# A change to a kernel

A Trainium2 kernel in raw Bass. Each change is traced through the code before it is run; then its result is given, and at the end why.

## The inputs

From the reference program:

~~~python
D_MODEL = 1024
BATCH = 1
SEQ = 256
DEPTH = 1
PLE_DIM = 256
MOBA_HEADS = 8
MOBA_HEAD_DIM = 64
MOBA_BLOCK = 256
MOBA_TOPK = 3
MOBA_Q_CHUNK = 32
ROPE_THETA = 500000.0
PARTIAL_ROT = MOBA_HEAD_DIM // 4
MOBA_W = MOBA_HEADS * MOBA_HEAD_DIM
MLA_HEADS = 8
MLA_Q_LORA = 512
MLA_KV_LORA = 256
MLA_NOPE = 64
MLA_ROPE = 32
MLA_V = 64
MLA_QK = MLA_NOPE + MLA_ROPE
MLA_ROPE_THETA = 10000.0
ATTN_Q_BLOCK = 128
PEER_HEADS = 8
PEER_N_KEYS = 128
PEER_N_EXPERTS = PEER_N_KEYS * PEER_N_KEYS
PEER_KEY_DIM = 256
PEER_TOPK = 16
PEER_TOKEN_CHUNK = 128
N_BRANCH = 2
IN_SPLITS = [MOBA_W, 2 * MOBA_W, 3 * MOBA_W, 3 * MOBA_W + MLA_Q_LORA,
             3 * MOBA_W + MLA_Q_LORA + MLA_KV_LORA,
             3 * MOBA_W + MLA_Q_LORA + MLA_KV_LORA + MLA_ROPE,
             3 * MOBA_W + MLA_Q_LORA + MLA_KV_LORA + MLA_ROPE + D_MODEL]
IN_COLS = 3 * MOBA_W + MLA_Q_LORA + MLA_KV_LORA + MLA_ROPE + N_BRANCH * D_MODEL
DEEPNORM_ALPHA = (2.0 * DEPTH) ** 0.25
NEG_INF = -1e30
def setup_inputs(seed: int = 0) -> dict:
    key = jax.random.key(seed)
    ks = jax.random.split(key, 24)
    f32 = jnp.float32
    L, D = DEPTH, D_MODEL
    def nrm(k, shape, scale):
        return jax.random.normal(k, shape, f32) * scale
    return {
        "x": nrm(ks[0], (BATCH, SEQ, D), 1.0),
        "p": nrm(ks[1], (DEPTH, BATCH, SEQ, PLE_DIM), 1.0),
        "w_in": nrm(ks[2], (L, D, IN_COLS), D ** -0.5),
        "b_gates": nrm(ks[3], (L, N_BRANCH, D), 0.02),
        "mla_q_norm": 1.0 + nrm(ks[4], (L, MLA_Q_LORA), 0.02),
        "w_q_up": nrm(ks[5], (L, MLA_Q_LORA, MLA_HEADS * MLA_QK), MLA_Q_LORA ** -0.5),
        "mla_kv_norm": 1.0 + nrm(ks[6], (L, MLA_KV_LORA), 0.02),
        "w_kv_up": nrm(ks[7], (L, MLA_KV_LORA, MLA_HEADS * (MLA_NOPE + MLA_V)), MLA_KV_LORA ** -0.5),
        "w_branch_moba": nrm(ks[8], (L, MOBA_W, D), MOBA_W ** -0.5),
        "w_branch_mla": nrm(ks[9], (L, MLA_HEADS * MLA_V, D), (MLA_HEADS * MLA_V) ** -0.5),
        "w_out": nrm(ks[10], (L, D, D), D ** -0.5 * DEEPNORM_BETA),
        "ln1_g": 1.0 + nrm(ks[11], (L, D), 0.02),
        "ln1_b": nrm(ks[12], (L, D), 0.02),
        "peer_w_q": nrm(ks[13], (L, D, PEER_HEADS * PEER_KEY_DIM), D ** -0.5),
        "peer_sub_keys": nrm(ks[14], (L, PEER_HEADS, 2, PEER_N_KEYS, PEER_KEY_DIM // 2), (PEER_KEY_DIM // 2) ** -0.5),
        "peer_u": nrm(ks[15], (L, PEER_N_EXPERTS, D), D ** -0.5),
        "peer_v": nrm(ks[16], (L, PEER_N_EXPERTS, D), DEEPNORM_BETA),
        "w_ple_proj": nrm(ks[17], (L, PLE_DIM, D), PLE_DIM ** -0.5 * DEEPNORM_BETA),
        "w_ple_gate": nrm(ks[18], (L, D, D), D ** -0.5),
        "b_ple_gate": nrm(ks[19], (L, D), 0.02),
        "ln2_g": 1.0 + nrm(ks[20], (L, D), 0.02),
        "ln2_b": nrm(ks[21], (L, D), 0.02),
    }
def setup_inputs(seed=0):
    import zlib
    import numpy as np
    out = dict(_drawn_inputs(seed))
    spreads = {}
    factors = {'b_gates': 8.0,
     'mla_q_norm': 7.383,
     'mla_kv_norm': 5.68,
     'b_ple_gate': 30.446,
     'ln2_g': 8.792,
     'ln2_b': 8.126}
    for name, (base, spread) in spreads.items():
        noise = np.random.default_rng([zlib.crc32(name.encode()), seed]).standard_normal(out[name].shape)
        drawn = base * np.exp(spread * noise) if base else spread * noise
        out[name] = __import__('jax').numpy.asarray(drawn.astype(out[name].dtype))
    for name, factor in factors.items():
        out[name] = (out[name] * factor).astype(out[name].dtype)
    return out
~~~

## The kernel

This version passes the check below. Parts that the changes do not touch are left out, as marked.

~~~python
from contextlib import ExitStack
import numpy as np
import concourse.bass as bass
from concourse import mybir
P = 128
D = 1024
T = 256
NT = T // P
KD = D // P
H = 8
DH = 64
ROT = DH // 4
QLORA, KVLORA, ROPE = 512, 256, 32
DQK = DH + ROPE
W = H * DH
Q0, K0, V0, CQ0, CKV0, KR0 = 0, W, 2 * W, 3 * W, 3 * W + QLORA, 3 * W + QLORA + KVLORA
TOK = KR0 + ROPE
IN_COLS = TOK + 2 * D
CHUNK = 256
PH = 8
NK = 128
DKH = 128
HP = 2 * PH
TK = 16
SLOTS = PH * TK
PLE = 256
OHT = 8
HEADS_AHEAD = 3
SIMS_AFTER = {3: 0, 8: 1, 12: 2}
BLOCKS = 4
FIRST = 4
SCORES_AHEAD = HEADS_AHEAD + 1
SLOTS_P = HEADS_AHEAD + 1
AHEAD = 24
AHEAD_LOW = 20
ALPHA = 2.0 ** 0.25
LN_EPS, RMS_EPS = 1e-5, 1e-6
NEG = -1e30
LOWEST = -3.0e38
# ... lines 40 to 43 left out
ALU = mybir.AluOpType
ACT = mybir.ActivationFunctionType
AX_X = mybir.AxisListType.X
C_ID, C_MASK, C_IOTA, C_ROPE = 0, P, P + T, 2 * P + T
ROPE_W = 2 * ROT + 2 * ROPE
C_COLS = C_ROPE + NT * ROPE_W
B_GATE, B_QN, B_KVN = 0, 2 * KD, 2 * KD + QLORA // P
B_COLS = B_KVN + KVLORA // P
KB = 1024
class Banks:
    def __init__(self, ctx, nc, psum, order):
        self.psum = psum
        self.full = [ctx.enter_context(nc.semaphore(f"bank_full{b}")) for b in range(8)]
        self.drained = [ctx.enter_context(nc.semaphore(f"bank_drained{b}")) for b in range(8)]
        self.order = order
        self.at = {name: g for g, name in enumerate(order)}
    def fill(self, pe, name):
        g = self.at[name]
        if g >= 8:
            pe.wait_ge(self.drained[g % 8], g // 8)
        return self.psum[g % 8]
    def filled(self, name, last):
        last.then_inc(self.full[self.at[name] % 8], 1)
    def read(self, eng, name):
        g = self.at[name]
        eng.wait_ge(self.full[g % 8], g // 8 + 1)
        return self.psum[g % 8]
    def drain(self, name, last):
        last.then_inc(self.drained[self.at[name] % 8], 1)
    def await_drained(self, eng, name):
        g = self.at[name]
        eng.wait_ge(self.drained[g % 8], g // 8 + 1)
class Steps:
    def __init__(self, ctx, nc, name):
        self.sem = ctx.enter_context(nc.semaphore(name))
        self.n = 0
    def done(self, ins):
        ins.then_inc(self.sem, 1)
        self.n += 1
    def wait(self, eng):
        eng.wait_ge(self.sem, self.n)
def over(eng, lo, hi, step, unroll=4):
    rounds = (hi - lo) // unroll
    if rounds:
        with eng.Fori(0, rounds) as i:
            for r in range(unroll):
                step(i * unroll + (lo + r), lo + r)
    for b in range(lo + rounds * unroll, hi):
        step(b, b)
# ... lines 93 to 120 left out
def memory(nc):
    m = {}
    base = -(-nc.sbuf_base // 32) * 32
    def put(name, shape, off, dt=F32):
        size = int(np.prod(shape[1:])) * (2 if dt == BF16 else 4)
        m[name] = nc.alloc_sbuf_tensor_at(name, shape, dt, offset=base + off)
        return off + -(-size // 32) * 32
# ... lines 128 to 166 left out
    assert base + o <= nc.sbuf_usable_end, o
    put("G", [P, NK, T], 0)
    o = put("subk", [P, HP, NK], 8 * KB)
    o = put("pqT", [P, HP, T], o)
    o = put("sims", [P, NT, HP, NK], o)
    o = put("sims2", [P, 4, NK], o)
    assert o <= 64 * KB, o
    o = put("b_hi", [P, 4, KD, P], 64 * KB, F32R)
    o = put("b_lo", [P, 4, KD, P], o, F32R)
    o = put("b_raw", [P, BLOCKS, KD, P], 112 * KB)
    assert o <= 128 * KB, o
    put("ahead", [P, AHEAD_LOW, T], 128 * KB)
    put("ahead_high", [P, AHEAD - AHEAD_LOW, T], 172 * KB)
    o = put("cand", [P, 2, TK * TK], 148 * KB)
    o = put("cand2", [P, 2, TK * TK], o)
# ... lines 182 to 193 left out
    o = put("pstat", [P, 2, NT, PH], o)
    o = put("oh1_plain", [P, 2, NK, OHT], 148 * KB, BF16)
    assert o == 152 * KB, o
    o = put("gateT", [P, T], o)
    o = put("keys", [P, 2, T], o, BF16)
    o = put("iota_t", [P, NK, OHT], o, BF16)
    o = put("oh1", [P, 2, OHT, NK], o)
    o = put("oh2", [P, 2, OHT, NK], o)
    assert o <= 172 * KB, o
    put("oh2_plain", [P, 2, NK, OHT], 192 * KB, BF16)
    o = put("u_raw", [P, 2, KD, P], 128 * KB)
    o = put("u_hi", [P, 2, KD, P], o, F32R)
# ... lines 206 to 215 left out
    assert o <= 196 * KB, o
    put("v_deep", [P, 2, D], 0)
    o = put("w_g_raw", [P, KD, D], 0)
    o = put("w_g_hi", [P, KD, D], o, F32R)
# ... lines 220 to 232 left out
def made_ahead(m, b):
    if isinstance(b, int) and b >= AHEAD_LOW:
        return m["ahead_high"][:, b - AHEAD_LOW, :]
    return m["ahead"][:, bass.ds(b, 1), :].rearrange("p o t -> p (o t)")
def rope(nc, dve, steps, src, dst, tmp, table, heads, rot, last):
    half = rot // 2
    cos = table[:, 0:rot].unsqueeze(1).to_broadcast([P, heads, rot])
    sin = table[:, rot:2 * rot].unsqueeze(1).to_broadcast([P, heads, rot])
    a, b = tmp
    steps.done(nc.vector.tensor_tensor(a, src, cos, ALU.mult))
    steps.done(nc.vector.tensor_tensor(b[:, :, 0:half], src[:, :, half:rot], sin[:, :, 0:half], ALU.mult))
    steps.done(nc.vector.tensor_tensor(b[:, :, half:rot], src[:, :, 0:half], sin[:, :, half:rot], ALU.mult))
    steps.wait(dve)
    last.done(nc.vector.tensor_tensor(dst, a, b, ALU.add))
    last.wait(dve)
def half_stats(nc, steps, st, z, c):
    steps.done(nc.vector.bn_stats(st[:, 6 * c:6 * c + 6], z[:, c * 512:(c + 1) * 512]))
# ... lines 250 to 264 left out
PAIRS = [(n, c) for n in range(NT) for c in range(2)]
HALVES = (slice(0, KD // 2), slice(KD // 2, KD))
QUP = ((0, 5 * DQK), (5 * DQK, H * DQK))
W_STARTS = list(range(0, KR0, CHUNK)) + list(range(TOK, IN_COLS, CHUNK))
W_WIDTHS = [CHUNK] * (KR0 // CHUNK - 1) + [CHUNK + ROPE] + [CHUNK] * (2 * D // CHUNK)
TOK_CHUNKS = KR0 // CHUNK
GPC = CHUNK // P
CQ_CHUNK = CQ0 // CHUNK
def front(nc, io, m, bank, block_in):
# ... lines 274 to 281 left out
    with ExitStack() as ctx:
        def sem(name):
            return ctx.enter_context(nc.semaphore(name))
# ... lines 285 to 310 left out
        def _(sp):
            xT = io["xT"].rearrange("(k p) t -> p k t", p=P)
            w_in = io["w_in"].rearrange("(k p) c -> p k c", p=P)
            for i, half in enumerate(HALVES):
                sp.dma_start(m["xT"][:, half], xT[:, half]).then_inc(x_in[i], 16)
                sp.dma_start(m["w_raw"][:, 0, half, 0:CHUNK], w_in[:, half, 0:CHUNK]).then_inc(w_first_in[i], 16)
            for c in range(n_chunks):
                if c == 2:
                    sp.wait_ge(w_first_ok, 2)
                if c > 2:
                    sp.wait_ge(w_ok, c - 2)
                a, w = W_STARTS[c], W_WIDTHS[c]
                if c:
                    sp.dma_start(m["w_raw"][:, c % 2, :, 0:w], w_in[:, :, a:a + w]).then_inc(w_in_sem[c % 2], 16)
                if c == 1:
                    sp.dma_start(m["consts"][:], io["consts"]).then_inc(c_in, 16)
                    sp.dma_start(m["cols"][:], io["cols"]).then_inc(b_in, 16)
                if 4 <= c < 4 + QLORA // P:
                    k = c - 4
                    sp.dma_start(m["w_q_up"][:, k, :], io["w_q_up"][k * P:(k + 1) * P, :]).then_inc(wq_in, 16)
                if 11 <= c < 11 + KVLORA // P:
                    k = c - 11
                    sp.dma_start(m["w_kv_up"][:, k, :], io["w_kv_up"][k * P:(k + 1) * P, :]).then_inc(wkv_in, 16)
            for b, w in enumerate(("w_branch_moba", "w_branch_mla")):
                sp.dma_start(m["w_br"][:, b], io[w].rearrange("(k p) c -> p k c", p=P)).then_inc(wb_in, 16)
            for j in (13, 15):
                bank.read(sp, ("gate", j))
            sp.dma_start(m["w_out"][:], io["w_out"].rearrange("(k p) c -> p k c", p=P)).then_inc(wo_in, 16)
            sp.dma_start(m["x_tok"][:], io["x"].rearrange("(n p) d -> p n d", p=P)).then_inc(xt_in, 16)
            sp.dma_start(m["ln1"][:, 0, :], io["ln1_g"].partition_broadcast(P)).then_inc(ln_in, 16)
            sp.dma_start(m["ln1"][:, 1, :], io["ln1_b"].partition_broadcast(P)).then_inc(ln_in, 16)
            bank.read(sp, ("br", KD - 1))
            for b in range(FIRST + BLOCKS):
                if b >= BLOCKS:
                    sp.wait_ge(b_first_ok, b - BLOCKS + 1)
                sp.dma_start(m["b_raw"][:, b % BLOCKS], io["peer_wqT"][b]).then_inc(block_in[b % BLOCKS], 16)
        @block.tensor
        def _(pe):
            def split_matmul(out, w, x, k, last):
                nc.tensor.matmul(out, w[0], x[0], start=(k == 0), stop=False)
                nc.tensor.matmul(out, w[0], x[1], start=False, stop=False)
                return nc.tensor.matmul(out, w[1], x[0], start=False, stop=last)
            def gate(j):
                c = TOK_CHUNKS + j // GPC
                if j % GPC == 0:
                    pe.wait_ge(w_ok, c)
                ps = bank.fill(pe, ("gate", j))
                cols = slice(j % GPC * P, (j % GPC + 1) * P)
                for k in range(KD):
                    last = split_matmul(ps[:, 0:T], [m[w][:, c % 2, k, cols] for w in ("wi_hi", "wi_lo")],
                                        [m[x][:, k, :] for x in ("x_hi", "x_lo")], k, k == KD - 1)
                bank.filled(("gate", j), last)
            def turn(name, blocks, width=P):
                ps = bank.fill(pe, name)
                for i, b in enumerate(blocks):
                    last = nc.tensor.transpose(ps[0:width, i * P:(i + 1) * P], b, ident)
                bank.filled(name, last)
# ... lines 368 to 409 left out
            KK = KVLORA // P
# ... lines 411 to 432 left out
            def operands(h):
                if h < H:
                    r = slice(DH * (h % 2), DH * (h % 2) + DH)
                    return m["qT"][r, h // 2, :], m["kT"][r, h // 2, :]
                return m["qmT"][0:DQK, h - H, :], m["kmT"][0:DQK, h - H, :]
# ... lines 438 to 453 left out
                bank.filled(("S", h), nc.tensor.matmul(ps[:, P:P + T], q[:, P:T], k[:, :], start=True, stop=True))
            def values(h):
                bank.await_drained(pe, ("PT", h))
                v = (lambda n: tok[:, n, V0 + h * DH:V0 + (h + 1) * DH]) if h < H else \
                    (lambda n: m["vm"][:, n, (h - H) * DH:(h - H + 1) * DH])
                pT = m["probsT"][:, h % HEADS_AHEAD]
                ps = bank.fill(pe, ("Y", h))
                nc.tensor.matmul(ps[0:DH, 0:P], v(0), pT[:, 0, :], start=True, stop=True)
                nc.tensor.matmul(ps[0:DH, P:T], v(0), pT[:, 1, :], start=True, stop=False)
                last = nc.tensor.matmul(ps[0:DH, P:T], v(1), pT[:, 2, :], start=False, stop=True)
                bank.filled(("Y", h), last)
# ... lines 465 to 475 left out
            for c in range(KD):
                pe.wait_ge(wb_ok, c + 1)
                ps = bank.fill(pe, ("br", c))
                for b in range(2):
                    K = W // P
# ... lines 481 to 499 left out
        def _(act):
            def copy_out(name, dst, src):
                bank.drain(name, nc.scalar.activation(dst, src(bank.read(act, name)), ACT.Copy))
            def w_hi(c):
                act.wait_ge(w_in_sem[c % 2], 16 * ((c + 1) // 2))
                if c >= 2:
                    used = c - 2
                    bank.read(act, ("tok", used, NT - 1) if used < TOK_CHUNKS
                              else ("gate", GPC * (used - TOK_CHUNKS) + GPC - 1))
                w = W_WIDTHS[c]
                nc.scalar.activation(m["wi_hi"][:, c % 2, :, 0:w], m["w_raw"][:, c % 2, :, 0:w],
                                     ACT.Copy).then_inc(w_hi_ok, 1)
# ... lines 512 to 517 left out
            for c in range(TOK_CHUNKS):
                a, w = W_STARTS[c], W_WIDTHS[c]
                for n in range(NT):
                    copy_out(("tok", c, n), tok[:, n, a:a + w], lambda ps: ps[:, 0:w])
                w_hi(c + 2)
            squares = m["scratch"]
# ... lines 524 to 535 left out
            def gate(j):
                ps = bank.read(act, ("gate", j))
                bank.drain(("gate", j), nc.scalar.activation(m["sigT"][:, j // KD, j % KD, :], ps[:, 0:T], ACT.Sigmoid,
                                                             bias=m["cols"][:, B_GATE + j:B_GATE + j + 1]))
                c = TOK_CHUNKS + j // GPC + 2
                if j % GPC == GPC - 1 and c < n_chunks:
                    w_hi(c)
            for j in range(8):
                gate(j)
            copy_out(("krT",), m["kmT"][DH:DQK, :, :], lambda ps: ps[0:ROPE, 0:T].unsqueeze(1).to_broadcast([ROPE, H, T]))
            for j in range(8, 12):
                gate(j)
# ... lines 548 to 550 left out
            for n in range(NT):
                for c, (a, b) in enumerate(QUP):
                    copy_out(("qup", n, c), m["qm"][:, n, a:b], lambda ps: ps[:, 0:b - a])
            for g in range(H // 2):
                copy_out(("knT", g), m["kmT"][0:DH, 2 * g:2 * g + 2, :],
                         lambda ps: ps[0:DH, :].rearrange("p (e t) -> p e t", e=2))
            for n in range(NT):
                copy_out(("vm", n), m["vm"][:, n, :], lambda ps: ps[:, 0:W])
            for j in range(12, 16):
                gate(j)
            for n in range(NT):
                for c in range(2):
                    copy_out(("qmT", n, c), m["qmT"][0:DQK, 4 * c:4 * c + 4, n * P:(n + 1) * P],
                             lambda ps: ps[0:DQK, :].rearrange("p (h t) -> p h t", h=4))
            def expo(h):
                act.wait_ge(nmax.sem, h + 1)
                for n in range(NT):
                    w = (n + 1) * P
                    pr = m["probs"][:, h % SLOTS_P, n, 0:w]
                    last = nc.scalar.activation(pr, pr, ACT.Exp, bias=nmx[:, 2 * h + n:2 * h + n + 1],
                                                accum_out=den[:, 2 * h + n:2 * h + n + 1])
                last.then_inc(exped, 1)
            def y_hi(h):
                ps = bank.read(act, ("Y", h))
                r = slice(DH * (h % 2), DH * (h % 2) + DH)
                nc.scalar.activation(m["yT_hi"][r, h // H, h % H // 2, :], ps[0:DH, 0:T], ACT.Copy).then_inc(y_hi_ok, 1)
            def wb_hi(c):
                if c == 0:
                    act.wait_ge(wb_in, 32)
                    bank.read(act, ("S", 2 * H - 1))
                if c >= 2:
                    bank.read(act, ("br", c - 2))
                nc.scalar.activation(m["wb_hi"][:, c % 2].rearrange("p (b k) e -> p b k e", b=2),
                                     m["w_br"][:, :, :, c * P:(c + 1) * P], ACT.Copy).then_inc(wb_hi_ok, 1)
            expo(0)
            expo(1)
            for h in range(2 * H):
# ... lines 588 to 593 left out
                if h >= HEADS_AHEAD:
                    bank.read(act, ("Y", h - HEADS_AHEAD))
                copy_out(("PT", h), m["probsT"][:, h % HEADS_AHEAD].rearrange("p a b -> p (a b)"), lambda ps: ps[:, 0:3 * P])
            y_hi(2 * H - 2)
            y_hi(2 * H - 1)
# ... lines 599 to 615 left out
            def table(n, rot):
                o = C_ROPE + n * ROPE_W + (0 if rot == ROT else 2 * ROT)
                return m["consts"][:, o:o + 2 * rot]
            def temps(heads, rot):
                return [x[:, 0:heads * rot].rearrange("p (h d) -> p h d", d=rot) for x in tmp]
            def w_lo(c):
                dve.wait_ge(w_hi_ok, c)
                w = W_WIDTHS[c]
                nc.vector.tensor_tensor(m["wi_lo"][:, c % 2, :, 0:w], m["w_raw"][:, c % 2, :, 0:w],
                                        m["wi_hi"][:, c % 2, :, 0:w].bitcast(F32), ALU.subtract).then_inc(w_ok, 1)
# ... lines 626 to 696 left out
            def normalise(h):
                dve.wait_ge(exped, h + 1)
                dv.done(nc.vector.reciprocal(rden[:, 2 * h:2 * h + 2], den[:, 2 * h:2 * h + 2]))
                dv.wait(dve)
                for n in range(NT):
                    pr = m["probs"][:, h % SLOTS_P, n, 0:(n + 1) * P]
                    last = nc.vector.tensor_scalar(pr, pr, rden[:, 2 * h + n:2 * h + n + 1], None, ALU.mult)
                probs_ok.done(last)
            def keep_y(h):
                ps = bank.read(dve, ("Y", h))
                r = slice(DH * (h % 2), DH * (h % 2) + DH)
                dve.wait_ge(y_hi_ok, h + 1)
                bank.drain(("Y", h), nc.vector.tensor_tensor(
                    m[f"yT_lo{h // H}"][r, h % H // 2, :], ps[0:DH, 0:T],
                    m["yT_hi"][r, h // H, h % H // 2, :].bitcast(F32), ALU.subtract))
            def wb_lo(c):
                dve.wait_ge(wb_hi_ok, c + 1)
                nc.vector.tensor_tensor(m["wb_lo"][:, c % 2].rearrange("p (b k) e -> p b k e", b=2),
                                        m["w_br"][:, :, :, c * P:(c + 1) * P],
                                        m["wb_hi"][:, c % 2].bitcast(F32).rearrange("p (b k) e -> p b k e", b=2),
                                        ALU.subtract).then_inc(wb_ok, 1)
# ... lines 718 to 765 left out
def split_product(nc, out, w_hi, w_lo, x_hi, x_lo):
    for k in range(KD):
        nc.tensor.matmul(out, w_hi[:, k, :], x_hi[:, k, :], start=(k == 0), stop=False)
        nc.tensor.matmul(out, w_hi[:, k, :], x_lo[:, k, :], start=False, stop=False)
        last = nc.tensor.matmul(out, w_lo[:, k, :], x_hi[:, k, :], start=False, stop=(k == KD - 1))
    return last
def route(nc, io, m, bank, b_in, v_in):
    consts = m["consts"]
    ident, iota = consts[:, C_ID:C_ID + P], consts[:, C_IOTA:C_IOTA + NK]
    iota16 = consts[:, C_IOTA:C_IOTA + TK]
    GT = 4
    RINGS = 2
    RAW, RING = BLOCKS, 4
    BODY = RINGS * OHT
    BANKS = BODY // GT
    with ExitStack() as ctx:
        def sem(name):
            return ctx.enter_context(nc.semaphore(name))
# ... lines 784 to 800 left out
        def _(sp):
            def load(src, base):
                def step(b, s):
                    sp.wait_ge(b_ok, b + base + 1)
                    sp.dma_start(m["b_raw"][:, s % RAW], src[bass.ds(b, 1)].rearrange("o p k e -> (o p) k e")
                                 ).then_inc(b_in[s % RAW], 16)
                return step
            sp.dma_start(m["subk"][:], io["subkT"].rearrange("h d n -> d h n")).then_inc(subk_in, 16)
            over(sp, FIRST + RAW, HP, load(io["peer_wqT"], 0))
            over(sp, 0, AHEAD, load(io["uT"], HP))
            sp.wait_ge(oh1_ok, T // OHT + RINGS)
            sp.dma_start(m["v_raw"][:, 0], io["v"][0]).then_inc(v_in[0], 16)
        @block.gpsimd
        def _(pool):
            def split_lo(b, s):
                pool.wait_ge(b_hi_ok, b + 1)
                pool.wait_ge(b_done, b + 1)
                nc.gpsimd.tensor_tensor(m["b_lo"][:, s % RING], m["b_raw"][:, s % RAW],
                                        m["b_hi"][:, s % RING].bitcast(F32), ALU.subtract).then_inc(b_ok, 1)
            over(pool, FIRST, HP + AHEAD, split_lo)
        @block.tensor
        def _(pe):
            def product(b, s, out):
                if not (isinstance(b, int) and b < FIRST):
                    pe.wait_ge(b_ok, b + 1 + RAW)
                return split_product(nc, out, m["b_hi"][:, s % RING], m["b_lo"][:, s % RING], m["h_hi"], m["h_lo"])
            def similarities(c):
                if c == 0:
                    pe.wait_ge(subk_in, 16)
                for i in range(4):
                    bank.await_drained(pe, ("pq", 4 * c + i))
                for n in range(NT):
                    ps = bank.fill(pe, ("sim", n, c))
                    for i in range(4):
                        hp = 4 * c + i
                        last = nc.tensor.matmul(ps[:, i * NK:(i + 1) * NK], m["pqT"][:, hp, n * P:(n + 1) * P],
                                                m["subk"][:, hp, :], start=True, stop=True)
                    bank.filled(("sim", n, c), last)
            for hp in range(HP):
                bank.filled(("pq", hp), product(hp, hp, bank.fill(pe, ("pq", hp))[:, 0:T]))
                if hp in SIMS_AFTER:
                    similarities(SIMS_AFTER[hp])
            similarities(3)
            spare = [len(bank.order) + n for n in range(2)]
            for n in range(2):
                name = bank.order[spare[n] - 8]
                bank.await_drained(pe, name)
            def activations(b, s):
                pe.wait_ge(a_gelu, b + 1)
                product(b + HP, s, bank.psum[spare[s % 2] % 8][:, 0:T]).then_inc(b_done, 1)
            over(pe, 0, AHEAD, activations)
            pe.wait_ge(a_gelu, AHEAD + 2)
            for w in range(3):
                if w < 2:
                    pe.wait_ge(keys_ok.sem, 2)
                else:
                    pe.wait_ge(slot_ok.sem, 1)
                ps = bank.fill(pe, ("slotT", w))
                for n in range(NT):
                    last = nc.tensor.transpose(ps[:, n * P:(n + 1) * P], m["slot"][:, w, n, :], ident)
                bank.filled(("slotT", w), last)
            for w in range(3):
                bank.await_drained(pe, ("slotT", w))
            with pe.Fori(0, T // BODY) as i:
                for g in range(BANKS):
                    pe.wait_ge(g_free, i * BANKS + g + 1)
                    slot, t0 = g * GT // OHT, g * GT % OHT
                    if t0 == 0:
                        pe.wait_ge(oh1_ok, i * RINGS + RINGS + slot + 1)
                        pe.wait_ge(oh_ready, i * RINGS + RINGS + slot + 1)
                    for j in range(GT):
                        last = nc.tensor.matmul(bank.psum[g][:, j * NK:(j + 1) * NK], m["oh2"][:, slot, t0 + j, :],
                                                m["oh1"][:, slot, t0 + j, :], start=True, stop=True)
                    last.then_inc(g_full, 1)
        @block.scalar
        def _(act):
            act.sem_inc(b_hi_ok, FIRST)
            act.sem_inc(b_ok, RAW + FIRST)
            act.sem_inc(b_done, RING)
            act.sem_inc(a_gelu, 2)
            def split_hi(b, s):
                act.wait_ge(b_in[s % RAW], b * 4 + (16 - 4 * (s % RAW)))
                act.wait_ge(b_done, b + 1)
                nc.scalar.activation(m["b_hi"][:, s % RING], m["b_raw"][:, s % RAW], ACT.Copy).then_inc(b_hi_ok, 1)
            def keep_sims(c):
                for n in range(NT):
                    ps = bank.read(act, ("sim", n, c))
                    bank.drain(("sim", n, c), nc.scalar.activation(
                        m["sims"][:, n, 4 * c:4 * c + 4, :], ps[:, :].rearrange("p (i k) -> p i k", k=NK), ACT.Copy))
            LEAD = FIRST - 1
            for hp in range(HP):
                if hp:
                    split_hi(hp + LEAD, hp + LEAD)
                ps = bank.read(act, ("pq", hp))
                act.sem_inc(b_done, 1)
                bank.drain(("pq", hp), nc.scalar.activation(m["pqT"][:, hp, :], ps[:, 0:T], ACT.Copy))
                if hp in SIMS_AFTER:
                    keep_sims(SIMS_AFTER[hp])
            keep_sims(3)
            def gelu(b, s):
                act.wait_ge(b_done, b + HP + 1 + RING)
                nc.scalar.activation(made_ahead(m, b),
                                     bank.psum[(len(bank.order) + s % 2) % 8][:, 0:T],
                                     ACT.Gelu).then_inc(a_gelu, 1)
            over(act, 0, AHEAD - LEAD, lambda b, s: (split_hi(b + HP + LEAD, s + LEAD), gelu(b, s)))
            for b in range(AHEAD - LEAD, AHEAD):
                gelu(b, b)
            nc.scalar.activation(m["small"][:, 156:157], ident[:, 0:1], ACT.Exp)
            act.wait_ge(exp_in.sem, 1)
            nc.scalar.activation(m["ex"][:], m["ex"][:], ACT.Exp).then_inc(exp_ok, 1)
            for w in range(3):
                bank.await_drained(act, ("slotT", w))
            act.sem_inc(g_free, BANKS)
            act.sem_inc(g_full, BANKS)
            act.sem_inc(oh1_ok, RINGS)
            act.sem_inc(oh_ready, RINGS)
            def widen(j, s):
                act.wait_ge(plain1_ok, j + 1)
                act.wait_ge(g_full, j * (OHT // GT) + OHT // GT)
                nc.scalar.activation(m["oh1"][:, s % RINGS], m["oh1_plain"][:, s % RINGS].rearrange("p k t -> p t k"),
                                     ACT.Copy).then_inc(oh1_ok, 1)
            def store(j, s):
                for g in range(OHT // GT):
                    act.wait_ge(g_full, j * (OHT // GT) + BANKS + g + 1)
                    nc.scalar.activation(m["G"][:, :, bass.ds(j * OHT + GT * g, GT)],
                                         bank.psum[(s % RINGS) * (OHT // GT) + g][:, :].rearrange("p (t i) -> p i t", t=GT),
                                         ACT.Copy).then_inc(g_free, 1)
            last = T // OHT - 1
            widen(0, 0)
            over(act, 0, last, lambda j, s: (widen(j + 1, s + 1), store(j, s)), unroll=RINGS)
            store(last, last)
        @block.vector
        def _(dve):
            def top16(rows):
# ... lines 935 to 946 left out
                dv.wait(dve)
            dv.done(nc.vector.tensor_copy(m["iota_t"][:], iota.unsqueeze(2).to_broadcast([P, NK, OHT])))
            heads = [P, NT * PH, TK]
            all_best, ex = (m[x][:].rearrange("p n h k -> p (n h) k") for x in ("best", "ex"))
# ... lines 951 to 985 left out
                        dv.done(nc.vector.tensor_tensor(
                            eq4, eq4, tf4[:, :, e, :].unsqueeze(2).to_broadcast([P, 2, TK, TK]), ALU.mult))
                    dv.wait(dve)
                    for e in range(2):
                        (keys_ok if final else dv).done(nc.vector.tensor_reduce(m["slot"][:, e, n, c * q:(c + 1) * q], m["eq"][:, e],
                                                        AX_X, ALU.add))
            dve.wait_ge(exp_ok, 1)
            dv.done(nc.vector.tensor_reduce(total, ex, AX_X, ALU.add))
            dv.wait(dve)
            dv.done(nc.vector.reciprocal(inverse, total))
            dv.wait(dve)
            slot_ok.done(nc.vector.tensor_tensor(m["slot"][:, 2].rearrange("p n (h k) -> p (n h) k", h=PH), ex,
                                                 inverse.unsqueeze(2).to_broadcast(heads), ALU.mult))
            for w, dst in enumerate((m["keys"][:, 0, :], m["keys"][:, 1, :], m["gateT"][:])):
                ps = bank.read(dve, ("slotT", w))
                bank.drain(("slotT", w), nc.vector.tensor_copy(dst, ps[:, 0:T]))
            for w in range(3):
                bank.await_drained(dve, ("slotT", w))
            rows = [P, NK, OHT]
            with dve.Fori(0, T // BODY) as i:
                for s in range(RINGS):
                    t = bass.ds(i * BODY + s * OHT, OHT)
                    dve.wait_ge(oh_ready, i * RINGS + s + 1)
                    nc.vector.tensor_tensor(m["oh2_plain"][:, s], m["iota_t"][:],
                                            m["keys"][:, 1, t].unsqueeze(1).to_broadcast(rows),
                                            ALU.is_equal).then_inc(plain2_ok, 1)
                    dve.wait_ge(oh1_ok, i * RINGS + s + 1)
                    nc.vector.tensor_tensor(m["oh1_plain"][:, s], m["iota_t"][:],
                                            m["keys"][:, 0, t].unsqueeze(1).to_broadcast(rows),
                                            ALU.is_equal).then_inc(plain1_ok, 1)
                    dve.wait_ge(plain2_ok, i * RINGS + s + 1)
                    dve.wait_ge(g_full, i * BANKS + (s + 1) * (OHT // GT))
                    nc.vector.tensor_tensor(m["oh2"][:, s], m["oh2_plain"][:, s].rearrange("p k t -> p t k"),
                                            m["gateT"][:, t].unsqueeze(2).to_broadcast([P, OHT, NK]),
                                            ALU.mult).then_inc(oh_ready, 1)
def experts(nc, io, m, bank, v_in):
    acts = [bank.psum[b][:, 0:T] for b in range(4)]
    prods = [bank.psum[b][:, T:2 * T] for b in range(4)]
    out = [[bank.psum[4 + 2 * n + c] for c in range(2)] for n in range(NT)]
    BANKS = 4
    RING = 2
    RAW_OVER = RING * KD * P // T
    HI_OVER = 2 * RAW_OVER
    DEEP = 2 * 4 * D // T // 4
    with ExitStack() as ctx:
        def sem(name):
            return ctx.enter_context(nc.semaphore(name))
        u_in = [sem(f"u_slot{k}") for k in range(RING)]
        v_deep_in = [sem(f"v_deep_slot{k}") for k in range(4)]
        v_late_in = [sem(f"v_late_slot{k}") for k in range(2)]
        u_hi_ok, v_hi_ok = sem("u_hi_ready"), sem("v_hi_ready")
        u_ok, v_ok = sem("u_split"), sem("v_split")
        gelu_ok, prod_ok, w_hi_ok = sem("gelu_ready"), sem("gated_ready"), sem("w_hi_ready")
        w_ok = sem("w_split")
        uh_done, wv_done = sem("uh_done"), sem("wv_done")
        tail_in = sem("tail_operands_in")
        gate_in = sem("w_ple_gate_in")
        gate_hi_ok = sem("w_ple_gate_hi")
        SLICES = 75
        SPLITS = SLICES + BANKS
        block = ctx.enter_context(nc.Block())
        def loads(b, s):
            return b * 8 + (16 - 8 * (s % 2))
        def v_early(b, s):
            return m["v_raw"][:, s % 2], v_in[s % 2], loads(b, s)
        def v_deep(b, s):
            slot = m["v_raw"][:, s % 4] if s % 4 < 2 else m["v_deep"][:, s % 4 - 2]
            return slot, v_deep_in[s % 4], (b - DEEP) * 4 + (16 - 4 * (s % 4))
        def v_late(b, s):
            return m["v_raw"][:, s % 2], v_late_in[s % 2], loads(b - (AHEAD - 1), s - (AHEAD - 1))
        @block.sync
        def _(sp):
            def load_v(b, s, where):
                slot, arrived, _ = where(b, s)
                sp.dma_start(slot, io["v"][bass.ds(b, 1)].rearrange("o p d -> (o p) d")).then_inc(arrived, 16)
            def load_v2(b, s, where):
                sp.wait_ge(v_ok, b + 1)
                load_v(b, s, where)
            def load_v4(b, s):
                sp.wait_ge(v_ok, b - 4 + 1 + RING)
                load_v(b, s, v_deep)
            def load_u(b, s):
                sp.wait_ge(u_ok, b - AHEAD + 1)
                sp.dma_start(m["u_raw"][:, s % RING], io["uT"][bass.ds(b, 1)].rearrange("o p k e -> (o p) k e")
                             ).then_inc(u_in[s % RING], 16)
            def load(b, s):
                load_v2(b, s, v_late)
                load_u(b + 1, s + 1)
            for b in range(1, DEEP):
                load_v2(b, b, v_early)
            for b in range(DEEP, DEEP + 2):
                load_v2(b, b, v_deep)
            sp.wait_ge(prod_ok, DEEP)
            for b in range(DEEP + 2, DEEP + 4):
                load_v(b, b, v_deep)
            over(sp, DEEP + 4, AHEAD - 1, load_v4)
            sp.wait_ge(prod_ok, RAW_OVER)
            over(sp, AHEAD - 1, SLICES, load)
            w_g = io["w_ple_gate"].rearrange("(k p) c -> p k c", p=P)
            sp.sem_inc(gate_in, 16)
            with sp.Fori(0, KD) as i:
                for r in range(BANKS):
                    load(i * BANKS + (SLICES + r), SLICES + r)
                sp.wait_ge(gate_in, i * 16 + 16)
                sp.dma_start(m["w_g_raw"][:, bass.ds(i, 1), :], w_g[:, bass.ds(i, 1), :]).then_inc(gate_in, 16)
            after = SLICES + KD * BANKS
            over(sp, after, after + BANKS, load)
            sp.dma_start(m["w_ple_proj"][:], io["w_ple_proj"].rearrange("(k p) c -> p k c", p=P)).then_inc(tail_in, 16)
            sp.dma_start(m["pT"][:], io["pT"].rearrange("(k p) t -> p k t", p=P)).then_inc(tail_in, 16)
            over(sp, after + BANKS, NK - 1, load)
            for j, w in enumerate(("b_ple_gate", "ln2_g", "ln2_b")):
                sp.dma_start(m["rows"][:, j, :], io[w].partition_broadcast(P)).then_inc(tail_in, 16)
            load_v2(NK - 1, NK - 1, v_late)
            sp.wait_ge(tail_in, 16 * 5)
        @block.tensor
        def _(pe):
            def activations(b, s):
                pe.wait_ge(u_ok, b - AHEAD + 1 + RING)
                pe.wait_ge(w_ok, b + 1)
                split_product(nc, acts[s % BANKS], m["u_hi"][:, s % RING], m[f"u_lo{s % RING}"],
                              m["h_hi"], m["h_lo"]).then_inc(uh_done, 1)
            def values(b, s):
                first = isinstance(b, int) and b == 0
                v = s % RING
                pe.wait_ge(v_hi_ok, b + 1)
                pe.wait_ge(w_hi_ok, b + 1)
                for w, x, start, tiles in (("w_hi", "v_hi", first, (0, 1)), ("w_hi", "v_lo", False, (1, 0)),
                                           ("w_lo", "v_hi", False, (0, 1))):
                    if x == "v_lo":
                        pe.wait_ge(v_ok, b + 1 + RING)
                    if w == "w_lo":
                        pe.wait_ge(w_ok, b + 1 + BANKS)
                    for n in tiles:
                        for c in range(2):
                            last = nc.tensor.matmul(out[n][c][:, :], m[w][:, v, n * P:(n + 1) * P],
                                                    m[x][:, v, c * 512:(c + 1) * 512],
                                                    start=start, stop=False, skip_group_check=True)
                last.then_inc(wv_done, 1)
            for b in range(3):
                values(b, b)
            over(pe, 3, AHEAD - 1, values)
            over(pe, AHEAD - 1, NK - 1, lambda b, s: (activations(b + 1, s + 1), values(b, s)))
            values(NK - 1, NK - 1)
        @block.scalar
        def _(act):
            for free, depth in ((u_ok, RING), (v_ok, RING), (uh_done, RING), (wv_done, RING), (w_ok, BANKS)):
                act.sem_inc(free, depth)
            def u_hi(b, s):
                act.wait_ge(u_in[s % RING], loads(b - AHEAD, s))
                act.wait_ge(uh_done, b - AHEAD + 1)
                nc.scalar.activation(m["u_hi"][:, s % RING], m["u_raw"][:, s % RING], ACT.Copy).then_inc(u_hi_ok, 1)
            def gelu(b, s):
                act.wait_ge(uh_done, b - AHEAD + 1 + RING)
                nc.scalar.activation(acts[s % BANKS], acts[s % BANKS], ACT.Gelu).then_inc(gelu_ok, 1)
            def v_and_w_hi(b, s, where=v_late):
                raw, arrived, count = where(b, s)
                act.wait_ge(arrived, count)
                act.wait_ge(wv_done, b + 1)
                nc.scalar.activation(m["v_hi"][:, s % RING], raw, ACT.Copy).then_inc(v_hi_ok, 1)
                act.wait_ge(prod_ok, b + 1)
                nc.scalar.activation(m["w_hi"][:, s % RING], prods[s % BANKS], ACT.Copy).then_inc(w_hi_ok, 1)
            over(act, 0, DEEP, lambda b, s: v_and_w_hi(b, s, v_early))
            over(act, DEEP, AHEAD - 1, lambda b, s: v_and_w_hi(b, s, v_deep))
            act.wait_ge(prod_ok, HI_OVER)
            u_hi(AHEAD, AHEAD)
            v_and_w_hi(AHEAD - 1, AHEAD - 1)
            def step(b, s):
                u_hi(b + 1, s + 1)
                gelu(b, s)
                v_and_w_hi(b, s)
            over(act, AHEAD, SPLITS, step)
            with act.Fori(0, KD) as i:
                for r in range(BANKS):
                    step(i * BANKS + (SPLITS + r), SPLITS + r)
                act.wait_ge(gate_in, i * 16 + 32)
                nc.scalar.activation(m["w_g_hi"][:, bass.ds(i, 1), :], m["w_g_raw"][:, bass.ds(i, 1), :],
                                     ACT.Copy).then_inc(gate_hi_ok, 1)
            over(act, SPLITS + KD * BANKS, NK - 1, step)
            gelu(NK - 1, NK - 1)
            v_and_w_hi(NK - 1, NK - 1)
        @block.vector
        def _(dve):
            def u_lo(b, s):
                dve.wait_ge(u_hi_ok, b - AHEAD + 1)
                dve.wait_ge(uh_done, b - AHEAD + 1)
                nc.vector.tensor_tensor(m[f"u_lo{s % RING}"][:], m["u_raw"][:, s % RING],
                                        m["u_hi"][:, s % RING].bitcast(F32), ALU.subtract).then_inc(u_ok, 1)
            def gated(b, s, a):
                nc.vector.tensor_tensor(prods[s % BANKS], a, m["G"][:, bass.ds(b, 1), :].rearrange("p o t -> p (o t)"),
                                        ALU.mult).then_inc(prod_ok, 1)
            def v_and_w_lo(b, s, where=v_late):
                v = s % RING
                dve.wait_ge(v_hi_ok, b + 1)
                nc.vector.tensor_tensor(m["v_lo"][:, v], where(b, s)[0], m["v_hi"][:, v].bitcast(F32),
                                        ALU.subtract).then_inc(v_ok, 1)
                dve.wait_ge(w_hi_ok, b + 1)
                nc.vector.tensor_tensor(m["w_lo"][:, v], prods[s % BANKS], m["w_hi"][:, v].bitcast(F32),
                                        ALU.subtract).then_inc(w_ok, 1)
            def step_ahead(b, s, where):
                gated(b, s, made_ahead(m, b))
                v_and_w_lo(b, s, where)
            def step(b, s):
                dve.wait_ge(gelu_ok, b - AHEAD + 1)
                gated(b, s, acts[s % BANKS])
                v_and_w_lo(b, s)
            def with_u(b, s):
                u_lo(b + 1, s + 1)
                step(b, s)
            over(dve, 0, DEEP, lambda b, s: step_ahead(b, s, v_early))
            over(dve, DEEP, AHEAD - 1, lambda b, s: step_ahead(b, s, v_deep))
            gated(AHEAD - 1, AHEAD - 1, made_ahead(m, AHEAD - 1))
            dve.wait_ge(prod_ok, AHEAD)
            u_lo(AHEAD, AHEAD)
            v_and_w_lo(AHEAD - 1, AHEAD - 1)
            over(dve, AHEAD, SPLITS, with_u)
            with dve.Fori(0, KD) as i:
                for r in range(BANKS):
                    with_u(i * BANKS + (SPLITS + r), SPLITS + r)
                dve.wait_ge(gate_hi_ok, i + 1)
                k = bass.ds(i, 1)
                nc.vector.tensor_tensor(m["w_g_lo"][:, k, :], m["w_g_raw"][:, k, :],
                                        m["w_g_hi"][:, k, :].bitcast(F32), ALU.subtract)
            over(dve, SPLITS + KD * BANKS, NK - 1, with_u)
            step(NK - 1, NK - 1)
def tail(nc, io, m, bank):
    ident = m["consts"][:, C_ID:C_ID + P]
    st = m["small"][:, 136:160]
    psum = bank.psum
    with ExitStack() as ctx:
        def sem(name):
            return ctx.enter_context(nc.semaphore(name))
        proj_full = sem("ple_proj_full")
        rT_full, gate_full = sem("rT_full"), sem("ple_gate_full")
        rT_hi_ok, rT_lo_ok = sem("rT_hi_ready"), sem("rT_lo_ready")
        sig_ok, out_done = sem("ple_sigmoid"), sem("out_written")
        var_ok, std_ok = sem("var2_ready"), sem("std2_ready")
        dv = Steps(ctx, nc, "tail_dve")
        r_ok = Steps(ctx, nc, "r_ready")
        logit_ok = Steps(ctx, nc, "ple_logits")
        y_ok = Steps(ctx, nc, "y_ready")
        block = ctx.enter_context(nc.Block())
        pairs = [(n, c) for n in range(NT) for c in range(2)]
        halves = [slice(c * 512, (c + 1) * 512) for c in range(2)]
        @block.tensor
        def _(pe):
            for j, (n, c) in enumerate(pairs):
                pe.wait_ge(r_ok.sem, j + 1)
                for i in range(4):
                    last = nc.tensor.transpose(psum[j][:, i * P:(i + 1) * P],
                                               m["r"][:, n, (4 * c + i) * P:(4 * c + i + 1) * P], ident)
                last.then_inc(rT_full, 1)
            for j, (n, c) in enumerate(pairs):
                for k in range(PLE // P):
                    last = nc.tensor.matmul(psum[4 + j][:, :], m["pT"][:, k, n * P:(n + 1) * P],
                                            m["w_ple_proj"][:, k, halves[c]], start=(k == 0), stop=(k == PLE // P - 1))
                last.then_inc(proj_full, 1)
            for j, (n, c) in enumerate(pairs):
                pe.wait_ge(rT_lo_ok, 2 * (n + 1))
                t = slice(n * P, (n + 1) * P)
                for k in range(KD):
                    nc.tensor.matmul(psum[j][:, :], m["rT_hi"][:, k, t], m["w_g_hi"][:, k, halves[c]],
                                     start=(k == 0), stop=False)
                    nc.tensor.matmul(psum[j][:, :], m["rT_hi"][:, k, t], m["w_g_lo"][:, k, halves[c]],
                                     start=False, stop=False)
                    last = nc.tensor.matmul(psum[j][:, :], m["rT_lo"][:, k, t], m["w_g_hi"][:, k, halves[c]],
                                            start=False, stop=(k == KD - 1))
                last.then_inc(gate_full, 1)
        @block.scalar
        def _(act):
            for j, (n, c) in enumerate(pairs):
                act.wait_ge(rT_full, j + 1)
                nc.scalar.activation(m["rT_hi"][:, 4 * c:4 * c + 4, n * P:(n + 1) * P],
                                     psum[j][:, :].rearrange("p (k t) -> p k t", t=P), ACT.Copy).then_inc(rT_hi_ok, 1)
            for n in range(NT):
                for c in range(2):
                    act.wait_ge(logit_ok.sem, 2 * n + c + 1)
                    x = m["sig"][:, n, halves[c]]
                    nc.scalar.activation(x, x, ACT.Sigmoid).then_inc(sig_ok, 1)
                if n == NT - 1:
                    nc.scalar.activation(st[:, 18:19], ident[:, 0:1], ACT.Sqrt)
                act.wait_ge(var_ok, n + 1)
                nc.scalar.activation(st[:, 15:16], st[:, 14:15], ACT.Sqrt).then_inc(std_ok, 1)
        @block.vector
        def _(dve):
            for j, (n, c) in enumerate(pairs):
                r_ok.done(nc.vector.scalar_tensor_tensor(out=m["r"][:, n, halves[c]], in0=m["h"][:, n, halves[c]],
                                                         scalar=ALPHA, in1=psum[4 + j][:, :],
                                                         op0=ALU.mult, op1=ALU.add))
            for j, (n, c) in enumerate(pairs):
                dve.wait_ge(rT_hi_ok, j + 1)
                hi = m["rT_hi"][:, 4 * c:4 * c + 4, n * P:(n + 1) * P]
                nc.vector.tensor_tensor(m["rT_lo"][:, 4 * c:4 * c + 4, n * P:(n + 1) * P],
                                        psum[j][:, :].rearrange("p (k t) -> p k t", t=P), hi.bitcast(F32),
                                        ALU.subtract).then_inc(rT_lo_ok, 1)
            r_ok.wait(dve)
            for n in range(NT):
                for c in range(2):
                    j = 2 * n + c
                    z = m["z"][:, n, halves[c]]
                    dve.wait_ge(gate_full, j + 1)
                    logit_ok.done(nc.vector.tensor_tensor(m["sig"][:, n, halves[c]], psum[j][:, :],
                                                          m["rows"][:, 0, halves[c]], ALU.add))
                    dve.wait_ge(proj_full, j + 1)
                    dve.wait_ge(sig_ok, j + 1)
                    dv.done(nc.vector.tensor_tensor(z, m["sig"][:, n, halves[c]], psum[4 + j][:, :], ALU.mult))
                    dv.wait(dve)
                    dv.done(nc.vector.tensor_tensor(z, z, m["r"][:, n, halves[c]], ALU.add))
                    dv.wait(dve)
                    half_stats(nc, dv, st, m["z"][:, n, :], c)
                layer_norm(nc, dve, dv, st, m["z"][:, n, :], m["y_out"][:, n, :], m["rows"][:, 1, :],
                           m["rows"][:, 2, :], var_ok, std_ok, n, y_ok)
        @block.sync
        def _(sp):
            for j, (n, c) in enumerate(pairs):
                sp.wait_ge(y_ok.sem, j + 1)
                sp.dma_start(io["out"][n * P:(n + 1) * P, halves[c]], m["y_out"][:, n, halves[c]]).then_inc(out_done, 16)
            sp.wait_ge(out_done, 16 * len(pairs))
def program(nc, io):
    m = memory(nc)
    with ExitStack() as ctx:
        psum = [ctx.enter_context(nc.psum_tensor(f"bank{b}", [P, 512], F32)) for b in range(8)]
        bank = Banks(ctx, nc, psum, group_order())
        b_in = [ctx.enter_context(nc.semaphore(f"block_slot{k}")) for k in range(BLOCKS)]
        v_in = [ctx.enter_context(nc.semaphore(f"v_slot{k}")) for k in range(2)]
        front(nc, io, m, bank, b_in)
        route(nc, io, m, bank, b_in, v_in)
        experts(nc, io, m, bank, v_in)
        tail(nc, io, m, bank)
def constants():
# ... lines 1315 to 1317 left out
    c[:, C_MASK + P:C_MASK + T] = np.where(k <= q, 0.0, NEG)
    c[:, C_IOTA:C_IOTA + NK] = np.arange(NK)
    for n in range(NT):
        o = C_ROPE + n * ROPE_W
# ... lines 1322 to 1328 left out
def kernel(**inputs):
# ... lines 1330 to 1332 left out
    arrays = {
# ... lines 1334 to 1344 left out
        "peer_wqT": i["peer_w_q"][0].reshape(KD, P, HP, DKH).transpose(2, 1, 0, 3),
        "subkT": i["peer_sub_keys"][0].reshape(HP, NK, DKH).transpose(0, 2, 1),
        "uT": i["peer_u"][0].reshape(NK, NK, KD, P).transpose(0, 3, 2, 1),
        "v": i["peer_v"][0].reshape(NK, NK, D),
        "w_ple_proj": i["w_ple_proj"][0],
        "w_ple_gate": i["w_ple_gate"][0],
# ... lines 1351 to 1359 left out
    for name, a in arrays.items():
        a = np.ascontiguousarray(a)
        feeds[f"{name}_dram"] = a
        io[name] = nc.dram_tensor(f"{name}_dram", a.shape, mybir.dt.from_np(a.dtype), kind="ExternalInput").ap()
    io["out"] = nc.dram_tensor("out_dram", (T, D), F32, kind="ExternalOutput").ap()
# ... lines 1365 to 1368 left out
~~~

## The check

Each version is built for the chip and then run in the instruction-level simulator with its race detector on. The run must end, and the outputs must be finite and agree with the reference within bounds. A version can fail by a data race, a semaphore race, a deadlock, NaN or inf, wrong values, a read of memory that it has not written, or a refusal by the build. The simulator fills memory that was never written with NaN and refuses most reads of bytes that still belong to an earlier tile.

## Change 1, to the kernel above

~~~diff
--- before.py
+++ after.py
@@ -1024,8 +1024,7 @@
     out = [[bank.psum[4 + 2 * n + c] for c in range(2)] for n in range(NT)]
     BANKS = 4
     RING = 2
-    RAW_OVER = RING * KD * P // T
-    HI_OVER = 2 * RAW_OVER
+    HI_OVER = 2 * RING * KD * P // T
     DEEP = 2 * 4 * D // T // 4
     with ExitStack() as ctx:
         def sem(name):
@@ -1070,7 +1069,7 @@
                              ).then_inc(u_in[s % RING], 16)
             def load(b, s):
                 load_v2(b, s, v_late)
-                load_u(b + 1, s + 1)
+                load_u(b + 2, s + 2)
             for b in range(1, DEEP):
                 load_v2(b, b, v_early)
             for b in range(DEEP, DEEP + 2):
@@ -1078,8 +1077,8 @@
             sp.wait_ge(prod_ok, DEEP)
             for b in range(DEEP + 2, DEEP + 4):
                 load_v(b, b, v_deep)
+            load_u(AHEAD, AHEAD)
             over(sp, DEEP + 4, AHEAD - 1, load_v4)
-            sp.wait_ge(prod_ok, RAW_OVER)
             over(sp, AHEAD - 1, SLICES, load)
             w_g = io["w_ple_gate"].rearrange("(k p) c -> p k c", p=P)
             sp.sem_inc(gate_in, 16)
@@ -1092,10 +1091,11 @@
             over(sp, after, after + BANKS, load)
             sp.dma_start(m["w_ple_proj"][:], io["w_ple_proj"].rearrange("(k p) c -> p k c", p=P)).then_inc(tail_in, 16)
             sp.dma_start(m["pT"][:], io["pT"].rearrange("(k p) t -> p k t", p=P)).then_inc(tail_in, 16)
-            over(sp, after + BANKS, NK - 1, load)
+            over(sp, after + BANKS, NK - 2, load)
             for j, w in enumerate(("b_ple_gate", "ln2_g", "ln2_b")):
                 sp.dma_start(m["rows"][:, j, :], io[w].partition_broadcast(P)).then_inc(tail_in, 16)
-            load_v2(NK - 1, NK - 1, v_late)
+            for b in range(NK - 2, NK):
+                load_v2(b, b, v_late)
             sp.wait_ge(tail_in, 16 * 5)
         @block.tensor
         def _(pe):
@@ -1145,9 +1145,11 @@
                 act.wait_ge(prod_ok, b + 1)
                 nc.scalar.activation(m["w_hi"][:, s % RING], prods[s % BANKS], ACT.Copy).then_inc(w_hi_ok, 1)
             over(act, 0, DEEP, lambda b, s: v_and_w_hi(b, s, v_early))
-            over(act, DEEP, AHEAD - 1, lambda b, s: v_and_w_hi(b, s, v_deep))
+            over(act, DEEP, AHEAD_LOW, lambda b, s: v_and_w_hi(b, s, v_deep))
             act.wait_ge(prod_ok, HI_OVER)
             u_hi(AHEAD, AHEAD)
+            for b in range(AHEAD_LOW, AHEAD - 1):
+                v_and_w_hi(b, b, v_deep)
             v_and_w_hi(AHEAD - 1, AHEAD - 1)
             def step(b, s):
                 u_hi(b + 1, s + 1)
@@ -1192,10 +1194,13 @@
                 u_lo(b + 1, s + 1)
                 step(b, s)
             over(dve, 0, DEEP, lambda b, s: step_ahead(b, s, v_early))
-            over(dve, DEEP, AHEAD - 1, lambda b, s: step_ahead(b, s, v_deep))
+            over(dve, DEEP, AHEAD_LOW, lambda b, s: step_ahead(b, s, v_deep))
+            dve.wait_ge(prod_ok, AHEAD_LOW)
+            u_lo(AHEAD, AHEAD)
+            for b in range(AHEAD_LOW, AHEAD - 1):
+                step_ahead(b, b, v_deep)
             gated(AHEAD - 1, AHEAD - 1, made_ahead(m, AHEAD - 1))
             dve.wait_ge(prod_ok, AHEAD)
-            u_lo(AHEAD, AHEAD)
             v_and_w_lo(AHEAD - 1, AHEAD - 1)
             over(dve, AHEAD, SPLITS, with_u)
             with dve.Fori(0, KD) as i:
~~~

### Trace

1. The hunks in order.
 - `RAW_OVER` is folded away; `HI_OVER` keeps 2·2·8·128/256 = 16.
 - `load` now fetches `u_raw` for b + 2 instead of b + 1 (`u_in`, `u_ok`).
 - On SP, `load_u(AHEAD, AHEAD)` goes after the v loads 10 and 11; the wait on `prod_ok` for `RAW_OVER` goes.
 - The last SP loop ends at NK-2; v 126 and 127 follow the `rows` DMAs.
 - On ScalarE the deep loop stops at 20, `u_hi(24)` moves ahead of blocks 20 to 22.
 - On VectorE the deep loop stops at 20; a wait for `prod_ok` 20 and `u_lo(24)` come before blocks 20 to 22.

2. Places. `ahead` starts at 128 KB with 20 blocks of 1 KB, ending at 148. `ahead_high` is blocks 20 to 23 at 172 to 176 KB. `u_raw` is 2·8·128·4 = 8 KB, 128 to 136, over blocks 0 to 7. `u_hi` is 136 to 144, over blocks 8 to 15. The `put` lines for `u_lo0` and `u_lo1` are left out.

3. Is `u_raw` written too early without the removed wait? The first writer is `load_u(AHEAD, AHEAD)`, slot 0, over blocks 0 to 3. Ahead of it on SP stands `sp.wait_ge(prod_ok, DEEP)`, with DEEP = 2·4·1024/256/4 = 8. `gated` increments `prod_ok` on its own completion, and VectorE is strict FIFO, so 8 means blocks 0 to 7 have been read. The later slot 1 write (u 25) covers blocks 4 to 7, under the same wait. The removed wait asked for 8 too, so nothing is lost.

4. Can u loads overwrite a live slot? `load_u` waits for `u_ok` b-23, and ScalarE pre-increments `u_ok` by 2.
 - u 24 needs 1 and u 25 (in `load(23)`) needs 2; both are met by the pre-increment and go to empty slots.
 - u 26 (in `load(24)`) needs 3, thus `u_lo(24)` complete. `u_lo` itself waits `u_hi_ok`, so both readers of slot 0 are done.
 - Middle trip b = 79 (Fori, i = 1, r = 0): u 81 needs 58, so 56 splits, 24 to 79, are done; the previous occupant of slot 1 is u 79. That closes it.
 - Last: `load(125)` fetches u 127, needing 104, so splits up to 125 are done.
 The index never passes 127, and each u from 24 to 127 is loaded once.

5. Do the arrival counts agree? `u_hi` waits for `loads(b - AHEAD, s)`: 16 for b = 24, 8 + 8 = 16 for 25, 32 for 26. Slot k = s % 2 keeps its parity, since every unrolled step is 4 wide. Could a second DMA on one semaphore satisfy the first wait, the danger the Trainium skill's DMA page describes for shared semaphores? The second load on a slot is issued only after `u_lo` of the first, which follows ScalarE's full-count wait. Only one load per `u_in` is in flight.

6. Is there a cycle? SP in `load(b)` stops at `u_lo(b)`, before it can load v b+1.
 - `u_lo(b)` on VectorE follows `step(b-1-1)` and precedes `step(b-1)`, in `with_u(b-1)`. It needs `u_hi(b)`, whose u arrived by `load(b-2)`, and `uh_done` b-23, so activations of b-2.
 - `u_hi(b)` on ScalarE follows `v_and_w_hi(b-2)`, needing v b-2, loaded earlier.
 - PE issues activations(b-2) before values(b-3), needing `w_ok` b-1, thus `w_lo` b-6, past already.
 None of these needs v b+1, which itself waits for `v_lo(b-1)`, later than `u_lo(b)` on VectorE. The chain runs down.

7. The early part. SP reaches `load_u(24)` after v 8 and 9, which wait for `v_ok` 9 and 10 (splits 6 and 7), and after `prod_ok` 8. ScalarE reaches `u_hi(24)` after `v_and_w_hi(19)`; v 19 is loaded later on SP, but that load waits for `v_ok` 18 only, so `v_lo(15)`. VectorE's `u_lo(24)` waits for `u_hi_ok` 1; ScalarE's path there needs `prod_ok` 20 at most, given by `gated(19)` before it. `uh_done` 1 comes from the pre-increment. No stall.

8. Is `u_hi(24)` safe over blocks 8 to 11? `act.wait_ge(prod_ok, HI_OVER)` stands directly before it, at 16. It covers slot 1 (blocks 12 to 15) for `u_hi(25)` as well.

9. Is `u_lo(24)` now written over unread blocks 20 to 23? It writes `u_lo0` because 24 % 2 = 0, after `dve.wait_ge(prod_ok, AHEAD_LOW)`, so blocks 0 to 19 are read. The offset is left out. After `u_hi` the counter is at 144 KB, and 4 KB there would be blocks 16 to 19 exactly; that is the natural place but it cannot be shown. `u_lo1` is first written by `u_lo(25)`, after `dve.wait_ge(prod_ok, AHEAD)`, so it is safe over any block.

10. Loop shapes. `over(…, DEEP, AHEAD_LOW, …)` is 12 trips, three rounds of four, no remainder; the register-indexed `made_ahead` stays in `ahead`. Blocks 20 to 22 are ints and go to `ahead_high[b - 20]`. `v_deep` at 20 wants 12·4 + 16 = 64, four loads on slot 0 (8, 12, 16, 20). Every b is handled once on each engine.

11. The end of SP. `over(sp, 111, 126, load)` is three rounds plus 123 to 125. The `rows` DMAs now follow `load(125)`: `v_ok` 126 means `v_lo` up to 123, thus `gated` up to 123 complete; formerly 124. If `rows` lies over `G`, blocks 0 to 123 are free. `w_g_raw`, `w_g_hi` and `w_g_lo` account for 96 KB; the `rows` offset is left out, and only block 124 would be newly exposed. v 126 has `v_ok` 127, arrival 103·8 + 8 = 832, which is 52 even loads from 24. `tail_in` still totals five.

12. Weighing. The riskiest new access is the VectorE write of `u_lo0` before blocks 20 to 23 are read, closed by the wait for `prod_ok` 20 if `u_lo0` lies in the low region; next is the earlier `u_raw` load, closed by `sp.wait_ge(prod_ok, DEEP)`. Printed lines show no fault; the residual risk is in two unseen offsets. The forecast is a pass.

Verdict before the run: it passes the check (chance of passing: 88 in 100).

### Result

The version passed the check.

## Why change 1 passed

A near version failed with a data race:

~~~text
RaceCondition: Single-core race (core 0)
READ(u_raw_113) without proper synchronization with prior op WRITE(u_raw_113) that updates u_slot1 to 32, but this READ only waited on u_slot1 >= 16. The prior op is SDMA packets on HWDGE queue of SP (qSPDynamicHW) engines 0,1,2,3,4,5,6,7,8,9,10,11,12,13,14,15 (#101 on engine 0).
Prior Instruction I-4255 :  SP DMACopy out=[dt.float32@u_raw_113_set+1024:[[2048, 128], [1, 1024]], R64[SP_bcreg0_lo:SP_bcreg0_hi]] in=[dt.float32@uT_dram_set:R[SP_tmp_4253][[1024, 128], [1, 1024]], R64[SP_bcreg0_lo:SP_bcreg0_hi]] queue=qSPDynamicHW mode=Copy oob_is_err=True cce_op=AluOpType.bypass single_packet=False ant_dge_precooked=True  update:S[u_slot1]+=16
[cut]
~~~

From that version to this one:

~~~diff
--- before.py
+++ after.py
@@ -1025,6 +1025,5 @@
     BANKS = 4
     RING = 2
-    RAW_OVER = RING * KD * P // T
-    HI_OVER = 2 * RAW_OVER
+    HI_OVER = 2 * RING * KD * P // T
     DEEP = 2 * 4 * D // T // 4
     with ExitStack() as ctx:
@@ -1079,6 +1078,5 @@
             for b in range(DEEP + 2, DEEP + 4):
                 load_v(b, b, v_deep)
-            for b in range(AHEAD, AHEAD + RING):
-                load_u(b, b)
+            load_u(AHEAD, AHEAD)
             over(sp, DEEP + 4, AHEAD - 1, load_v4)
             over(sp, AHEAD - 1, SLICES, load)
~~~

The place most easily broken is the hand-over from the single preload to the loop. `load` now fetches u b + 2, so `over(sp, AHEAD - 1, SLICES, load)` begins at b = 23 and fetches u 25 itself. Only u 24 is left to load beforehand, and `load_u(AHEAD, AHEAD)` does just that; blocks 24 to 127 are each loaded once.

In the near version `for b in range(AHEAD, AHEAD + RING)` loaded 24 and 25, and `load(23)` loaded 25 again. Both passes need only `u_ok` 2, which `act.sem_inc(free, depth)` grants in advance, so that wait did not hold the second DMA behind the reads of the first. `u_hi(25)` waits for `loads(1, 25)` = 16, which the first DMA supplies, while the second raises `u_slot1` to 32. The message shows exactly this: a write to slot 1 (offset +1024) updating to 32, and a read that waited for 16.

The deciding rule, of which the message shows a case: a compute read and a DMA write on SP's queue of the same bytes must be ordered, either by a wait that proves the write complete, direct or through another engine's wait, or by holding the write back until the read is done. The DMA page adds that two in-flight DMAs sharing a semaphore can fill a count early.

Dropping the `RAW_OVER` wait costs nothing: `sp.wait_ge(prod_ok, DEEP)` already asks for the same 8. The chip was not run.

The trace in hindsight. The forecast was right. Step 4 decided it, with "each u from 24 to 127 is loaded once", and step 5 added that each `u_in` has a single load in flight; the near version breaks both. Recounted: `load_u(25)` needs `u_ok` 2, `load_u(26)` needs 3, and `loads(1, 25)` is 16. Step 9 rested on the unprinted offset of `u_lo0` with a guess of 144 KB, and step 11 on the unprinted offset of `rows` and the shape of `w_g_lo`; the pass settles both doubts for the simulator only.

To carry over. When a prefetch loop's look-ahead is lengthened, list which indices the preload and the loop's first trip each fetch: an index loaded twice puts a second DMA behind a wait count that the first already meets.
